# A change to a kernel

A Trainium2 kernel in Tile for eight cores. Each change is traced through the code before it is run; then its result is given, and at the end why.

## The inputs

From the reference program:

~~~python
D_MODEL = 1024
BATCH = 1
SEQ = 512
DEPTH = 2
CHUNK = 64
N_META = 16
N_MIXERS = 2
ATTN_WINDOW = 128
WINDOW_CHUNKS = ATTN_WINDOW // CHUNK
HEAD_DIM = 64
N_Q_HEADS = D_MODEL // HEAD_DIM
N_KV_HEADS = N_Q_HEADS // 4
GQA_GROUP = N_Q_HEADS // N_KV_HEADS
Q_DIM = N_Q_HEADS * HEAD_DIM
KV_DIM = N_KV_HEADS * HEAD_DIM
QKV_DIM = Q_DIM + 2 * KV_DIM
GLA_HEADS = 4
GLA_KEY_DIM = D_MODEL // 2
GLA_VAL_DIM = D_MODEL
GLA_DK = GLA_KEY_DIM // GLA_HEADS
GLA_DV = GLA_VAL_DIM // GLA_HEADS
GLA_GATE_RANK = 16
GLA_TAU = 16.0
GLA_IN_DIM = 2 * GLA_KEY_DIM + 2 * GLA_VAL_DIM + GLA_GATE_RANK
N_GROUPS = 4
EXPERTS_PER_GROUP = 4
N_EXPERTS = N_GROUPS * EXPERTS_PER_GROUP
TOP_K = 2
D_EXPERT = D_MODEL // 4
DEEPNORM_ALPHA = (2 * DEPTH) ** 0.25
DEEPNORM_BETA = (8 * DEPTH) ** -0.25
LN_EPS = 1e-5
RMS_EPS = 1e-6
N_ATTN_LAYERS = (DEPTH + 1) // 2
N_GLA_LAYERS = DEPTH // 2
kernel_name = "hybrid_swa_sink_gla_hier_moe_deepnorm"
_drawn_inputs = setup_float32
def setup_float32(seed: int = 0) -> dict:
    key = jax.random.key(0)
    ks = jax.random.split(key, 24)
    def w(k, shape, fan_in, gain=1.0):
        return jax.random.normal(k, shape, jnp.float32) * (fan_in ** -0.5) * gain
    na, ng = N_ATTN_LAYERS, N_GLA_LAYERS
    return {
        'x': jax.random.normal(ks[0], (BATCH, SEQ, D_MODEL), jnp.float32),
        'meta_tokens': jax.random.normal(ks[1], (N_META, D_MODEL), jnp.float32),
        'attn_w_in': w(ks[2], (na, D_MODEL, QKV_DIM), D_MODEL),
        'attn_sinks': 0.5 * jax.random.normal(ks[3], (na, N_Q_HEADS), jnp.float32),
        'attn_w_out': w(ks[4], (na, Q_DIM, D_MODEL), Q_DIM, DEEPNORM_BETA),
        'gla_w_in': w(ks[5], (ng, D_MODEL, GLA_IN_DIM), D_MODEL),
        'gla_w_gate_up': w(ks[6], (ng, GLA_GATE_RANK, GLA_KEY_DIM), GLA_GATE_RANK),
        'gla_b_gate': 0.1 * jax.random.normal(ks[7], (ng, GLA_KEY_DIM), jnp.float32),
        'gla_norm_g': 1.0 + 0.02 * jax.random.normal(ks[8], (ng, GLA_VAL_DIM), jnp.float32),
        'gla_w_out': w(ks[9], (ng, GLA_VAL_DIM, D_MODEL), GLA_VAL_DIM, DEEPNORM_BETA),
        'moe_w_group': w(ks[10], (DEPTH, D_MODEL, N_GROUPS), D_MODEL),
        'moe_b_group': 0.01 * jax.random.normal(ks[11], (DEPTH, N_GROUPS), jnp.float32),
        'moe_w_router': w(ks[12], (DEPTH, N_GROUPS, D_MODEL, EXPERTS_PER_GROUP), D_MODEL),
        'moe_b_router': 0.01 * jax.random.normal(ks[13], (DEPTH, N_GROUPS, EXPERTS_PER_GROUP), jnp.float32),
        'moe_w_gate': w(ks[14], (DEPTH, N_EXPERTS, D_MODEL, D_EXPERT), D_MODEL),
        'moe_w_up': w(ks[15], (DEPTH, N_EXPERTS, D_MODEL, D_EXPERT), D_MODEL),
        'moe_w_down': w(ks[16], (DEPTH, N_EXPERTS, D_EXPERT, D_MODEL), D_EXPERT, DEEPNORM_BETA),
        'ln_g': 1.0 + 0.02 * jax.random.normal(ks[17], (DEPTH, 2, D_MODEL), jnp.float32),
        'ln_b': 0.02 * jax.random.normal(ks[18], (DEPTH, 2, D_MODEL), jnp.float32),
    }
def setup_float32(seed=0):
    import zlib
    import numpy as np
    out = dict(_drawn_inputs(seed))
    spreads = {}
    factors = {'attn_sinks': 6.341,
     'gla_b_gate': 4.829,
     'gla_norm_g': 8.0,
     'moe_b_group': 5.502,
     'moe_b_router': 8.0}
    for name, (base, spread) in spreads.items():
        noise = np.random.default_rng([zlib.crc32(name.encode()), seed]).standard_normal(out[name].shape)
        drawn = base * np.exp(spread * noise) if base else spread * noise
        out[name] = __import__('jax').numpy.asarray(drawn.astype(out[name].dtype))
    for name, factor in factors.items():
        out[name] = (out[name] * factor).astype(out[name].dtype)
    return out
def setup_inputs():
    return {k: jnp.asarray(v).astype(jnp.bfloat16) for k, v in setup_float32(0).items()}
~~~

## The kernel

This version passes the check below. Parts that the changes do not touch are left out, as marked.

~~~python
# ... lines 1 to 3 stand in the diff
F32 = mybir.dt.float32
BF16 = mybir.dt.bfloat16
AF = mybir.ActivationFunctionType
ALU = mybir.AluOpType
AX = mybir.AxisListType
GROUPS = [list(range(8))]
D = 1024
KT = 8
T = 80
NM = 16
C = 20
ALPHA = 4.0 ** 0.25
LN_EPS = 1e-5
RMS_EPS = 1e-6
def input_shard_spec():
    return {}
def _tables():
# ... lines 21 to 25 left out
    dist = np.abs(qpos[:, :, None] - kpos[:, None, :])
    dist[:, :NM, NM:] = 1e9
    dist[0, :, T:] = 1e9
    m0 = np.zeros((8, 128, 2), np.float32)
    m0[0] = 1.0
    m0[:, NM:, 1] = 1.0
    m0[0, :, 1] = 1.0
    const = np.zeros((128, 3, 128), np.float32)
# ... lines 34 to 40 stand in the diff
    dist_t = nc.inline_tensor(dist_np, name="tab_dist")
    m0_t = nc.inline_tensor(m0_np, name="tab_m0")
    const_t = nc.inline_tensor(const_np, name="tab_const")
    slopes = [2.0 ** (-8.0 * (h + 1) / 16.0) for h in range(16)]
# ... lines 45 to 52 stand in the diff
        def mbank():
            return pm.tile([T, 512], F32, name="mx", tag="mx")
# ... lines 55 to 108 stand in the diff
            g_ = ap.tile([T, D], BF16, name=f"lng{i}")
            b_ = ap.tile([T, D], BF16, name=f"lnb{i}")
            sync(out=g_[:], in_=ins["ln_g"][i // 2, i % 2:i % 2 + 1, :].to_broadcast([T, D]))
            sync(out=b_[:], in_=ins["ln_b"][i // 2, i % 2:i % 2 + 1, :].to_broadcast([T, D]))
            lng_b[i] = g_
            lnb_b[i] = b_
        wg, wu, wd = {}, {}, {}
        def load_moe(i):
            pre = "s" if i else "t"
            for e in range(2):
                ts = []
                for j, (nm, kk) in enumerate((("moe_w_gate", KT), ("moe_w_up", KT), ("moe_w_down", 2))):
                    t = wp.tile([128, kk, 2048 // kk], BF16, name=f"m{i}{e}{j}", tag=f"{pre}{e * 3 + j}")
# ... lines 122 to 153 stand in the diff
        rb = ap.tile([T, 2, 2, 20], F32, name="rb")
        lnT = ap.tile([128, 76], F32, name="lnT")
        def setup_dve():
# ... lines 157 to 162 stand in the diff
                nc.gpsimd.tensor_tensor(out=gW[:, i], in0=wv[:, i], in1=gb, op=ALU.mult)
                nc.gpsimd.tensor_tensor(out=bW[:, i], in0=wv[:, i], in1=bb, op=ALU.mult)
                nc.vector.tensor_reduce(out=su[:, i, 0, :].rearrange("p (s n) -> p s n", n=4), in_=gW[:, i].rearrange("p s k n -> p s n k"), axis=AX.X, op=ALU.add)
                nc.vector.tensor_reduce(out=su[:, i, 1, :].rearrange("p (s n) -> p s n", n=4), in_=bW[:, i].rearrange("p s k n -> p s n k"), axis=AX.X, op=ALU.add)
            nc.vector.tensor_tensor(out=su[0:1, :, 1, :], in0=su[0:1, :, 1, :], in1=brow[:], op=ALU.add)
            return su
        def setup_pe(su):
            pb = bank([T, 80])
            nc.tensor.matmul(pb[:], lhsT=ones32[:, 0:T], rhs=su[:].rearrange("p i c n -> p (i c n)"), start=True, stop=True)
            nc.vector.tensor_copy(rb[:].rearrange("p i c n -> p (i c n)"), pb[:])
            pt = bank([128, 76], BF16)
            nc.tensor.transpose(pt[:], rows[:], identb[0:76, 0:76])
            nc.vector.tensor_copy(lnT[:], pt[:])
        def lg(idx, k):
            return lnT[:, idx * 8 + k:idx * 8 + k + 1]
        def lb(idx, k):
            return lnT[:, 32 + idx * 8 + k:33 + idx * 8 + k]
        def stats(mix):
            st = ap.tile([T, 2, 6], F32, name="ln_st")
            for n in range(2):
                nc.vector.bn_stats(out=st[:, n, :], in_=mix[n][:])
            mv = ap.tile([T, 2], F32, name="ln_mv")
            nc.vector.bn_aggr(out=mv[:], in_=st[:])
            rs = ap.tile([T, 1], F32, name="ln_rs")
# ... lines 187 to 195 stand in the diff
                nc.scalar.copy(r[:, n * 512:(n + 1) * 512], mix[n][:])
            return r
        def xhat(r, mv, rs, nmr):
            x = ap.tile([T, D], BF16, name="xhb")
# ... lines 200 to 209 stand in the diff
        def moe(i, mix, hout, after_dispatch, after_return):
# ... lines 211 to 235 stand in the diff
                nc.vector.tensor_reduce(out=gm[:], in_=lgt[:, 0:4], axis=AX.X, op=ALU.max)
                pen = mp.tile([T, 4], F32, name="pen")
                nc.vector.tensor_scalar(out=pen[:], in0=lgt[:, 0:4], scalar1=gm[:], scalar2=1.0, op0=ALU.is_ge, op1=ALU.subtract)
                em = mp.tile([T, 4, 4], F32, name="em")
                nc.vector.scalar_tensor_tensor(out=em[:], in0=pen[:, :, None].to_broadcast([T, 4, 4]), scalar=1e30, in1=lgt[:, 4:20].rearrange("p (g e) -> p g e", g=4), op0=ALU.mult, op1=ALU.add)
                emf = em[:].rearrange("p g e -> p (g e)")
                t8 = mp.tile([T, 8], F32, name="t8")
                nc.vector.max(out=t8[:], in_=emf)
# ... lines 244 to 250 stand in the diff
                iv = iota1[:].rearrange("p (s e) c -> p e s c", e=2)
                pv = posm[:].rearrange("p (s e) -> p e s", e=2)
                for e in range(2):
# ... lines 254 to 267 stand in the diff
                    for e in range(2):
                        cc.wait_inc(cc.sems[e], incs[e], acquire=[rcv[:, e]])
                ngm = mp.tile([T, 2], F32, name="ngm")
                nc.vector.tensor_scalar_mul(ngm[:, 0:1], gm[:], -1.0)
                nc.vector.tensor_scalar_mul(ngm[:, 1:2], t8[:, 0:1], -1.0)
                eg = mp.tile([T, 4], F32, name="eg")
                gs = mp.tile([T, 1], F32, name="gs")
# ... lines 275 to 288 left out
                for e in range(2):
                    nc.vector.tensor_tensor(out=dq[:, e].rearrange("p (s c) -> p s c", s=8), in0=dsp[:, e, :, 0:16], in1=wv[:, e, :, None].to_broadcast([T, 8, 16]), op=ALU.mult)
                    nc.vector.tensor_tensor(out=dq2[:, e].rearrange("p (s c) -> p s c", s=8), in0=dsp[:, e, :, 16:C], in1=wv[:, e, :, None].to_broadcast([T, 8, C - 16]), op=ALU.mult)
                pt = bank([128, 3, T], BF16)
                for e in range(2):
                    nc.tensor.transpose(pt[:, e, :], dq[:, e, :], identb[0:T, 0:T])
                nc.tensor.transpose(pt[0:64, 2, :], dq2[:].rearrange("p e c -> p (e c)"), identb[0:T, 0:T])
# ... lines 296 to 302 stand in the diff
                z2 = mp.tile([64, D], BF16, name=f"z2{i}")
                for e in range(2):
                    ha = mp.tile([128, 2, 128], BF16, name="ha", bufs=2)
                    hc = mp.tile([128, 2, 32], BF16, name="hc", bufs=2)
                    for ft in range(2):
                        pgt = bank([128, 8, C])
                        put = bank([128, 8, C])
# ... lines 310 to 319 left out
                    for n in range(2):
                        s = slice(n * 512, (n + 1) * 512)
                        pa = bank([128, 512])
                        pb = bank([64, 512])
                        for ft in range(2):
                            nc.tensor.matmul(pa[:], lhsT=ha[:, ft], rhs=wd[i, e][:, ft, s], start=(ft == 0), stop=(ft == 1))
                        for ft in range(2):
# ... lines 327 to 333 stand in the diff
                        o = slice(e * 32, e * 32 + 32)
                        a = cc.remote_dma_broadcast_einops(z1[:, e, :], y1[:, e, :], remote_sem=cc.sems[e], rearrange="R (S a) f -> S (R a) f", sizes={"a": 16})
                        b = cc.remote_dma_broadcast_einops(z2[o, :], y2[o, :], remote_sem=cc.sems[e], rearrange="R (S a) f -> S (R a) f", sizes={"a": 4})
                        incs.append(a + b)
                    cc.wait_inc(cc.sems[0], incs[0], acquire=[z1[:, 0, :], z2[0:32, :]])
# ... lines 339 to 344 stand in the diff
                    s = slice(n * 512, (n + 1) * 512)
                    nc.tensor.matmul(out[n][:], lhsT=dwT[:, 1, :], rhs=z1[:, 1, s], start=False, stop=False)
                    last = nc.tensor.matmul(out[n][:], lhsT=dwT[0:64, 2, :], rhs=z2[:, s], start=False, stop=True)
                after_return(last)
                return out
        def after(dmas, inst):
            for d in dmas:
                tc.add_manual_dep(d.ins, inst.ins.name, mybir.DependencyInfo(mybir.DependencyClass.Sync, mybir.DependencyReason.DATA), reason="bulk load behind the exchange")
# ... lines 353 to 358 stand in the diff
            for k in range(4):
                kk = q * 4 + k
                nc.tensor.transpose(pb[:, k, 0:T], xm[:, kk * 128:(kk + 1) * 128], identb[0:T, 0:T])
                nc.tensor.transpose(pb[:, k, T:144], xp[:, kk * 128:(kk + 1) * 128], identb[0:64, 0:64])
            if q == 0:
                nc.vector.tensor_copy(xT[:, 0:4, :], pb[:])
            else:
# ... lines 366 to 374 stand in the diff
                nc.tensor.matmul(pk[:], lhsT=wK[:, k, j * 128:(j + 1) * 128], rhs=xT[:, k, :], start=(k == 0), stop=(k == KT - 1))
            for b in range(2):
# ... lines 377 to 389 stand in the diff
        rden = at.tile([T, 16], F32, name="rden")
# ... lines 391 to 434 stand in the diff
            ov = osb[:].rearrange("p h d -> p (h d)")
            for j in range(2):
                k = q * 2 + j
                nc.tensor.transpose(pb[:, j, :], ov[:, k * 128:(k + 1) * 128], identb[0:T, 0:T])
            nc.vector.tensor_copy(oT[:, q * 2:q * 2 + 2], pb[:])
# ... lines 440 to 460 stand in the diff
        gw = {}
        giw = ins["gla_w_in"][0]
        def gated_cols(lo, n, name, inst):
            w = wp.tile([128, KT, n], BF16, name=name, tag=name)
            d = sync(out=w[:], in_=giw[:, lo:lo + n].rearrange("(k p) n -> p k n", p=128))
            after([d], inst)
            gw[name] = w
        w_gu = ap.tile([16, 512], BF16, name="w_gu")
# ... lines 469 to 506 stand in the diff
                for k in range(KT):
                    nc.tensor.matmul(p[:, h, :], lhsT=w[:, k, h * 128:(h + 1) * 128], rhs=hT[:, k, :], start=(k == 0), stop=(k == KT - 1))
            return p
        def proj_tok(w):
            p = bank([T, 512])
            for k in range(KT):
                nc.tensor.matmul(p[:], lhsT=hT[:, k, :], rhs=w[:, k, :], start=(k == 0), stop=(k == KT - 1))
# ... lines 514 to 574 left out
        pq2 = proj_T(gw["gq"], 4)
        qd = gp.tile([128, 4, T], BF16, name="qd")
        nc.vector.scalar_tensor_tensor(out=qd[:], in0=pq2[:], scalar=128.0 ** -0.5, in1=edec[:], op0=ALU.mult, op1=ALU.mult)
        pA = bank([T, 4, T])
        for h in range(4):
            nc.tensor.matmul(pA[:, h, :], lhsT=kib[:, h, :], rhs=qd[:, h, :], start=True, stop=True)
        aT = gp.tile([T, 4, T], BF16, name="aT")
# ... lines 582 to 588 stand in the diff
        nc.gpsimd.memset(stb[:, 0, :], 0.0)
        nc.scalar.copy(stb[:, 1, :], msr[:, 0, 0:128])
        for j in range(1, 7):
            prev = stt[:, j, :] if j > 1 else msr[:, 0, 0:128]
            nc.vector.scalar_tensor_tensor(out=stt[:, j + 1, :], in0=prev, scalar=dr[:, j:j + 1], in1=msr[:, j, 0:128], op0=ALU.mult, op1=ALU.add)
            nc.scalar.copy(stb[:, j + 1, :], stt[:, j + 1, :])
# ... lines 595 to 607 stand in the diff
        for q in range(2):
            po = bank([128, 2, 2, T])
            for hh in range(2):
# ... lines 611 to 641 stand in the diff
        u = fp.tile([T, D], F32, name="u")
        for n in range(2):
            s = slice(n * 512, (n + 1) * 512)
            nc.vector.scalar_tensor_tensor(out=u[:, s], in0=y2[n][:], scalar=mv[:, 0:1], in1=lng_b[3][:, s], op0=ALU.subtract, op1=ALU.mult)
            nc.vector.scalar_tensor_tensor(out=fin[:, s], in0=u[:, s], scalar=rs[:], in1=lnb_b[3][:, s], op0=ALU.mult, op1=ALU.add)
        allo = [fp.tile([64, 8, 512], BF16, name=f"allo{n}") for n in range(2)]
        with tc.collective(replica_groups=GROUPS, shared_outs=[a[:] for a in allo], sems=2) as cc:
            incs = [cc.remote_dma_broadcast_einops(allo[n][:], fin[NM:T, n * 512:(n + 1) * 512], remote_sem=cc.sems[n], repeat="R p f -> S p R f") for n in range(2)]
# ... lines 650 to 654 left out
~~~

## The check

Each version is built for the chip and then run in the instruction-level simulator with its race detector on. The run must end, and the outputs must be finite and agree with the reference within bounds. A version can fail by a data race, a semaphore race, a deadlock, NaN or inf, wrong values, a read of memory that it has not written, or a refusal by the build. The simulator fills memory that was never written with NaN and refuses most reads of bytes that still belong to an earlier tile. Tile gives a tile its slot at its first write; tiles of one tag take their slots in the order in which the code first writes them, while other ready work may be reordered; a deadlock over slots is found when the kernel is built. The race detector takes semaphore waits and drains, with what follows from them, as order. Queue order serves between TensorE's matmuls and transposes, except in the row-tile case below; on another engine it does not order a compute instruction's write after an earlier compute instruction's read, whatever the distance. It also counts as data races, when nothing orders them, two engines on one PSUM bank and 32-partition quadrant, reads included; two matmuls from different row tiles of one tiling mode into one bank and quadrant; and two Pool instructions in which different Q7 cores both read or both write the same 16 partitions, the cores being counted from each operand's start partition. A wait on an engine's compute instruction covers its earlier compute instructions. Most reads of SBUF or PSUM bytes last written under another tensor's name are refused, padding included.

## Change 1, to the kernel above

~~~diff
--- before.py
+++ after.py
@@ -1,3 +1,4 @@
+import ml_dtypes
 import numpy as np
 import concourse.bass as bass
 from concourse import mybir
@@ -34,7 +35,7 @@
     const[:, 0] = np.eye(128)
     const[:, 1] = np.triu(np.ones((128, 128)), 1)
     const[:, 2] = np.triu(np.ones((128, 128)), 0)
-    return dist.astype(np.float32), m0, const
+    return dist.astype(np.float32), m0, const.astype(ml_dtypes.bfloat16)
 def kernel(tc, ins, outs):
     nc = tc.nc
     dist_np, m0_np, const_np = _tables()
@@ -45,8 +46,10 @@
     with (
         tc.tile_pool(name="wts", bufs=1) as wp,
         tc.tile_pool(name="act", bufs=1) as ap,
-        tc.tile_pool(name="ps", bufs=6, space=bass.MemoryType.PSUM) as pp,
+        tc.tile_pool(name="ps", bufs=5, space=bass.MemoryType.PSUM) as pp,
         tc.tile_pool(name="psm", bufs=2, space=bass.MemoryType.PSUM) as pm,
+        tc.tile_pool(name="psw", bufs=1, space=bass.MemoryType.PSUM) as pw,
+        tc.manual_schedule(),
     ):
         def bank(shape, dt=F32):
             return pp.tile(shape, dt, name="bk", tag="bk")
@@ -55,54 +58,62 @@
         pid = nc.sync.partition_id()
         prev0 = ((pid + 7) % 8) * 64
         sync = nc.sync.dma_start
+        def cols(src, lo, n, name, tag=None):
+            w = wp.tile([128, KT, n], BF16, name=name, tag=tag or name)
+            sync(out=w[:], in_=src[:, lo:lo + n].rearrange("(k p) n -> p k n", p=128))
+            return w
+        warm_in = ap.tile([128, 512], BF16, name="warm_in")
+        nc.vector.memset(warm_in[:], 0.0)
+        warm_out = pw.tile([128, 512], F32, name="warm_out")
+        def warm(n):
+            for _ in range(n):
+                nc.tensor.matmul(warm_out[:], lhsT=warm_in[:, 0:128], rhs=warm_in[:], start=True, stop=True)
+        awi = ins["attn_w_in"][0]
         xm = ap.tile([T, D], BF16, name="xm")
         xp = ap.tile([64, D], BF16, name="xp")
         dist = ap.tile([T, 144], F32, name="dist")
         m0 = ap.tile([128, 2], F32, name="m0")
-        cst = ap.tile([128, 3, 128], F32, name="cst")
+        cstb = ap.tile([128, 3, 128], BF16, name="cstb")
         sinkb = ap.tile([T, 16], BF16, name="sinkb")
-        nc.scalar.dma_start(out=cst[:], in_=const_t[:, :, :])
+        nc.scalar.dma_start(out=cstb[:], in_=const_t[:, :, :])
         nc.scalar.dma_start(out=xm[0:NM, :], in_=ins["meta_tokens"][:, :])
         nc.scalar.dma_start(out=sinkb[:], in_=ins["attn_sinks"][0:1, :].to_broadcast([T, 16]))
+        wK = cols(awi, 1024, 256, "wK", "s0")
         sync(out=xm[NM:T, :], in_=ins["x"][0, bass.ds(pid * 64, 64), :])
         sync(out=xp[:], in_=ins["x"][0, bass.ds(prev0, 64), :])
-        def cols(src, lo, n, name, tag=None):
-            w = wp.tile([128, KT, n], BF16, name=name, tag=tag or name)
-            sync(out=w[:], in_=src[:, lo:lo + n].rearrange("(k p) n -> p k n", p=128))
-            return w
-        awi = ins["attn_w_in"][0]
-        wK = cols(awi, 1024, 256, "wK", "s0")
         sync(out=dist[:], in_=dist_t[bass.ds(pid, 1), :, :].rearrange("o p k -> (o p) k"))
         wV = cols(awi, 1280, 256, "wV", "s1")
-        wQ = [cols(awi, 0, 256, "wQ0", "s2")]
+        wQ = [cols(awi, 0, 256, "wQ0", "s2"), cols(awi, 256, 256, "wQ1", "s3")]
         sync(out=m0[:], in_=m0_t[bass.ds(pid, 1), :, :].rearrange("o p k -> (o p) k"))
-        wr = ap.tile([128, 2, 5, 32], BF16, name="wr")
-        sync(out=wr[:, :, 0, :], in_=ins["moe_w_group"].rearrange("i (p k) n -> p i (k n)", p=128))
-        for i in range(2):
-            sync(out=wr[:, i, 1:5, :], in_=ins["moe_w_router"][i].rearrange("g (p k) n -> p g (k n)", p=128))
-        wQ.append(cols(awi, 256, 256, "wQ1", "s3"))
-        g8 = ap.tile([128, 2, 2, 8], BF16, name="g8")
-        sync(out=g8[:, 0], in_=ins["ln_g"][:, 0, :].rearrange("i (p k) -> p i k", p=128))
-        sync(out=g8[:, 1], in_=ins["ln_b"][:, 0, :].rearrange("i (p k) -> p i k", p=128))
-        brow = ap.tile([1, 2, 20], BF16, name="brow")
-        sync(out=brow[:, :, 0:4], in_=ins["moe_b_group"][None, :, :])
-        sync(out=brow[:, :, 4:20], in_=ins["moe_b_router"].rearrange("i g e -> i (g e)")[None, :, :])
-        rows = ap.tile([76, 128], BF16, name="rows")
-        sync(out=rows[0:32, :], in_=ins["ln_g"].rearrange("i j (k p) -> (i j k) p", p=128))
-        sync(out=rows[32:64, :], in_=ins["ln_b"].rearrange("i j (k p) -> (i j k) p", p=128))
-        sync(out=rows[64:72, :], in_=ins["gla_norm_g"].rearrange("i (k p) -> (i k) p", p=128))
-        sync(out=rows[72:76, :], in_=ins["gla_b_gate"].rearrange("i (k p) -> (i k) p", p=128))
         for q in range(2, 4):
             wQ.append(cols(awi, q * 256, 256, f"wQ{q}", f"s{q + 2}"))
-        wAO = []
         def load_rows(src, name):
             out = []
             for q in range(4):
                 w = wp.tile([128, 2, D], BF16, name=f"{name}{q}", tag=f"ao{q}")
-                sync(out=w[:], in_=src[q * 256:(q + 1) * 256, :].rearrange("(k p) n -> p k n", p=128))
+                d = sync(out=w[:], in_=src[q * 256:(q + 1) * 256, :].rearrange("(k p) n -> p k n", p=128))
                 out.append(w)
-            return out
-        wAO = load_rows(ins["attn_w_out"][0], "wAO")
+                if q == 0:
+                    first = d
+            return out, first
+        wAO, _ = load_rows(ins["attn_w_out"][0], "wAO")
+        wr = ap.tile([128, 2, 5, 32], BF16, name="wr")
+        g8 = ap.tile([128, 2, 2, 8], BF16, name="g8")
+        brow = ap.tile([1, 2, 20], BF16, name="brow")
+        rows = ap.tile([76, 128], BF16, name="rows")
+        pool_loads = [
+            lambda: nc.gpsimd.dma_start(out=wr[:, :, 0, :], in_=ins["moe_w_group"].rearrange("i (p k) n -> p i (k n)", p=128)),
+            lambda: nc.gpsimd.dma_start(out=wr[:, 0, 1:5, :], in_=ins["moe_w_router"][0].rearrange("g (p k) n -> p g (k n)", p=128)),
+            lambda: nc.gpsimd.dma_start(out=wr[:, 1, 1:5, :], in_=ins["moe_w_router"][1].rearrange("g (p k) n -> p g (k n)", p=128)),
+            lambda: nc.gpsimd.dma_start(out=g8[:, 0], in_=ins["ln_g"][:, 0, :].rearrange("i (p k) -> p i k", p=128)),
+            lambda: nc.gpsimd.dma_start(out=g8[:, 1], in_=ins["ln_b"][:, 0, :].rearrange("i (p k) -> p i k", p=128)),
+            lambda: nc.gpsimd.dma_start(out=brow[:, :, 0:4], in_=ins["moe_b_group"][None, :, :]),
+            lambda: nc.gpsimd.dma_start(out=brow[:, :, 4:20], in_=ins["moe_b_router"].rearrange("i g e -> i (g e)")[None, :, :]),
+            lambda: nc.gpsimd.dma_start(out=rows[0:32, :], in_=ins["ln_g"].rearrange("i j (k p) -> (i j k) p", p=128)),
+            lambda: nc.gpsimd.dma_start(out=rows[32:64, :], in_=ins["ln_b"].rearrange("i j (k p) -> (i j k) p", p=128)),
+            lambda: nc.gpsimd.dma_start(out=rows[64:72, :], in_=ins["gla_norm_g"].rearrange("i (k p) -> (i k) p", p=128)),
+            lambda: nc.gpsimd.dma_start(out=rows[72:76, :], in_=ins["gla_b_gate"].rearrange("i (k p) -> (i k) p", p=128)),
+        ]
         lng_b = [None] * 4
         lnb_b = [None] * 4
         def load_ln(i):
@@ -122,32 +133,30 @@
                     sync(out=t[:], in_=ins[nm][i, bass.ds(pid * 2 + e, 1), :, :].rearrange("o (k p) f -> p (o k) f", p=128))
                     ts.append(t)
                 wg[i, e], wu[i, e], wd[i, e] = ts
+        load_ln(0)
         load_moe(0)
-        load_ln(0)
-        load_ln(1)
-        ident = cst[:, 0, :]
-        identb = ap.tile([128, 128], BF16, name="identb")
-        nc.vector.tensor_copy(identb[:], cst[:, 0, :])
-        ustrict = ap.tile([T, T], BF16, name="ustrict")
-        nc.gpsimd.tensor_copy(ustrict[:], cst[0:T, 1, 0:T])
-        iota1 = ap.tile([T, 16, C], F32, name="iota1")
-        nc.gpsimd.iota(iota1[:], pattern=[[0, 16], [1, C]], base=1, channel_multiplier=0, allow_small_or_imprecise_dtypes=True)
-        ones32 = ap.tile([128, 128], F32, name="ones32")
-        nc.gpsimd.memset(ones32[:], 1.0)
-        onesb = ap.tile([128, 128], BF16, name="onesb")
-        nc.gpsimd.memset(onesb[:], 1.0)
-        neghalf = ap.tile([128, 4 * T], F32, name="neghalf")
-        nc.gpsimd.memset(neghalf[:], -0.5)
+        identb = cstb[:, 0, :]
+        ustrict = cstb[0:T, 1, 0:T]
+        dum = ap.tile([1, 2], F32, name="dum")
+        nc.gpsimd.memset(dum[:], 1.0)
         alI = ap.tile([T, T], F32, name="alI")
-        nc.gpsimd.tensor_scalar(out=alI[:], in0=cst[0:T, 0, 0:T], scalar1=ALPHA, scalar2=None, op0=ALU.mult)
+        nc.gpsimd.tensor_scalar(out=alI[:], in0=cstb[0:T, 0, 0:T], scalar1=ALPHA, scalar2=None, op0=ALU.mult)
         alH = ap.tile([T, T], BF16, name="alH")
         nc.gpsimd.tensor_copy(alH[:], alI[:])
         alL = ap.tile([T, T], BF16, name="alL")
         nc.gpsimd.tensor_tensor(out=alL[:], in0=alI[:], in1=alH[:], op=ALU.subtract)
+        pool_loads[0]()
+        pool_loads[1]()
+        pool_loads[3]()
+        pool_loads[4]()
+        pool_loads[2]()
+        cst = ap.tile([128, 3, 128], F32, name="cst")
+        ident = cst[:, 0, :]
+        iota1 = ap.tile([T, 16, C], F32, name="iota1")
+        ones32 = ap.tile([128, 128], F32, name="ones32")
+        onesb = ap.tile([128, 128], BF16, name="onesb")
+        neghalf = ap.tile([128, 4], F32, name="neghalf")
         sink = ap.tile([T, 16], F32, name="sink")
-        nc.vector.tensor_copy(sink[:], sinkb[:])
-        dum = ap.tile([1, 2], F32, name="dum")
-        nc.gpsimd.memset(dum[:], 0.0)
         def preload(func):
             nc.scalar.activation(out=dum[:, 1:2], in_=dum[:, 0:1], func=func)
         gW = ap.tile([128, 2, 5, 8, 4], F32, name="gW")
@@ -157,6 +166,10 @@
             wv = wr[:].rearrange("p i s (k n) -> p i s k n", n=4)
             bW = ap.tile([128, 2, 5, 8, 4], F32, name="bW")
             su = ap.tile([128, 2, 2, 20], F32, name="su")
+            nc.gpsimd.memset(ones32[:], 1.0)
+            nc.gpsimd.memset(onesb[:], 1.0)
+            nc.gpsimd.memset(neghalf[:], -0.5)
+            nc.gpsimd.iota(iota1[:], pattern=[[0, 16], [1, C]], base=1, channel_multiplier=0, allow_small_or_imprecise_dtypes=True)
             for i in range(2):
                 gb = g8[:, 0, i, None, :, None].to_broadcast([128, 5, 8, 4])
                 bb = g8[:, 1, i, None, :, None].to_broadcast([128, 5, 8, 4])
@@ -187,9 +200,11 @@
             ve = ap.tile([T, 1], F32, name="ln_ve")
             nc.vector.tensor_scalar(out=ve[:], in0=mv[:, 1:2], scalar1=LN_EPS, scalar2=None, op0=ALU.add)
             nc.gpsimd.tensor_tensor(out=rs[:], in0=ve[:], in1=neghalf[0:T, 0:1], op=ALU.pow)
+            return mv, rs
+        def neg_mean(mv, rs):
             nmr = ap.tile([T, 1], F32, name="ln_nmr")
             nc.vector.scalar_tensor_tensor(out=nmr[:], in0=mv[:, 0:1], scalar=-1.0, in1=rs[:], op0=ALU.mult, op1=ALU.mult)
-            return mv, rs, nmr
+            return nmr
         def copy_r(mix):
             r = ap.tile([T, D], F32, name="ln_r")
             for n in range(2):
@@ -200,10 +215,14 @@
             nc.vector.tensor_scalar(out=x[:, 0:512], in0=r[:, 0:512], scalar1=mv[:, 0:1], scalar2=rs[:], op0=ALU.subtract, op1=ALU.mult)
             nc.scalar.activation(out=x[:, 512:1024], in_=r[:, 512:1024], func=AF.Identity, scale=rs[:], bias=nmr[:])
             return x
-        def full_h(idx, r, mv, rs, out):
-            nc.gpsimd.tensor_scalar(out=out[:], in0=r[:], scalar1=mv[:, 0:1], scalar2=rs[:], op0=ALU.subtract, op1=ALU.mult)
-            nc.gpsimd.tensor_tensor(out=out[:], in0=out[:], in1=lng_b[idx][:], op=ALU.mult)
-            nc.gpsimd.tensor_tensor(out=out[:], in0=out[:], in1=lnb_b[idx][:], op=ALU.add)
+        def center(idx, r, mv):
+            for n in range(2):
+                s = slice(n * 512, (n + 1) * 512)
+                nc.vector.scalar_tensor_tensor(out=r[:, s], in0=r[:, s], scalar=mv[:, 0:1], in1=lng_b[idx][:, s], op0=ALU.subtract, op1=ALU.mult)
+        def finish_h(idx, r, rs, out):
+            for n in range(2):
+                s = slice(n * 512, (n + 1) * 512)
+                nc.vector.scalar_tensor_tensor(out=out[:, s], in0=r[:, s], scalar=rs[:], in1=lnb_b[idx][:, s], op0=ALU.mult, op1=ALU.add)
         def residual(mix, h):
             for n in range(2):
                 nc.tensor.matmul(mix[n][:], lhsT=alI[:], rhs=h[:, n * 512:(n + 1) * 512], start=True, stop=False)
@@ -211,25 +230,29 @@
             idx = 2 * i
             with tc.tile_pool(name=f"moe{i}", bufs=1, reuse_waits="tile") as mp:
                 r = copy_r(mix)
-                mv, rs, nmr = stats(mix)
+                mv, rs = stats(mix)
+                warm(4)
                 xt = mp.tile([128, KT, T], F32, name="xt")
+                u = mp.tile([T, D], F32, name="u")
                 rv = r[:].rearrange("t (p k) -> t p k", k=8)
                 for q in range(2):
                     pb = bank([128, 4, T])
                     for k in range(4):
                         nc.tensor.transpose(pb[:, k, :], rv[:, :, q * 4 + k], ident[0:T, 0:T])
-                    if q == 0:
-                        nc.scalar.copy(xt[:, 0:4, :], pb[:])
-                    else:
-                        nc.vector.tensor_copy(xt[:, 4:8, :], pb[:])
+                    nc.scalar.copy(xt[:, q * 4:q * 4 + 4, :], pb[:])
+                warm(2)
+                for n in range(2):
+                    s = slice(n * 512, (n + 1) * 512)
+                    nc.vector.scalar_tensor_tensor(out=u[:, s], in0=r[:, s], scalar=mv[:, 0:1], in1=lng_b[idx][:, s], op0=ALU.subtract, op1=ALU.mult)
                 pl = bank([T, 20])
                 for k in range(KT):
                     nc.tensor.matmul(pl[:].rearrange("p (s n) -> p s n", n=4), lhsT=xt[:, k, :], rhs=gW[:, i, :, k, :], start=(k == 0), stop=(k == KT - 1))
+                warm(4)
+                nmr = neg_mean(mv, rs)
                 c1 = mp.tile([T, 20], F32, name="c1")
                 nc.vector.scalar_tensor_tensor(out=c1[:], in0=rb[:, i, 0, :], scalar=nmr[:], in1=rb[:, i, 1, :], op0=ALU.mult, op1=ALU.add)
                 xb = ap.tile([T, D], BF16, name="xhb")
-                nc.scalar.activation(out=xb[:, 512:1024], in_=r[:, 512:1024], func=AF.Identity, scale=rs[:], bias=nmr[:])
-                nc.scalar.activation(out=xb[:, 0:512], in_=r[:, 0:512], func=AF.Identity, scale=rs[:], bias=nmr[:])
+                finish_h(idx, u, rs, xb)
                 lgt = mp.tile([T, 20], F32, name="lgt")
                 nc.vector.scalar_tensor_tensor(out=lgt[:], in0=pl[:], scalar=rs[:], in1=c1[:], op0=ALU.mult, op1=ALU.add)
                 gm = mp.tile([T, 1], F32, name="gm")
@@ -244,7 +267,8 @@
                 sel = mp.tile([T, 16], BF16, name="sel")
                 nc.vector.tensor_scalar(out=sel[:], in0=emf, scalar1=t8[:, 1:2], scalar2=m0[0:T, 1:2], op0=ALU.is_ge, op1=ALU.mult)
                 pq = bank([T, 16])
-                nc.tensor.matmul(pq[:], lhsT=ustrict[:], rhs=sel[:], start=True, stop=True)
+                nc.tensor.matmul(pq[:], lhsT=ustrict, rhs=sel[:], start=True, stop=True)
+                warm(3)
                 posm = mp.tile([T, 16], F32, name="posm")
                 nc.vector.scalar_tensor_tensor(out=posm[:], in0=pq[:], scalar=1.0, in1=sel[:], op0=ALU.add, op1=ALU.mult)
                 dsp = mp.tile([T, 2, 8, C], BF16, name="dsp")
@@ -254,14 +278,17 @@
                     nc.vector.tensor_tensor(out=dsp[:, e], in0=iv[:, e], in1=pv[:, e, :, None].to_broadcast([T, 8, C]), op=ALU.is_equal)
                 snd = mp.tile([128, 2, 8, KT, C], BF16, name="snd")
                 rcv = mp.tile([128, 2, 8, KT, C], BF16, name=f"rcv{i}")
+                snv = snd[:].rearrange("p e s k c -> p e k s c")
                 for e in range(2):
-                    for k in range(KT):
-                        pg = bank([128, 8, C])
-                        nc.tensor.matmul(pg[:].rearrange("p s c -> p (s c)"), lhsT=xb[:, k * 128:(k + 1) * 128], rhs=dsp[:, e].rearrange("p s c -> p (s c)"), start=True, stop=True)
-                        if k % 2 == 0:
-                            nc.scalar.activation(out=snd[:, e, :, k, :], in_=pg[:], func=AF.Identity, scale=lg(idx, k), bias=lb(idx, k))
+                    for j, (lo, hi) in enumerate(((0, 3), (3, 6), (6, 8))):
+                        pg = bank([128, 3, 8 * C])
+                        for k in range(lo, hi):
+                            nc.tensor.matmul(pg[:, k - lo, :], lhsT=xb[:, k * 128:(k + 1) * 128], rhs=dsp[:, e].rearrange("p s c -> p (s c)"), start=True, stop=True)
+                        src = pg[:, 0:hi - lo, :].rearrange("p k (s c) -> p k s c", c=C)
+                        if (e + j) % 2 == 0:
+                            nc.scalar.copy(snv[:, e, lo:hi], src)
                         else:
-                            nc.vector.tensor_scalar(out=snd[:, e, :, k, :], in0=pg[:], scalar1=lg(idx, k), scalar2=lb(idx, k), op0=ALU.mult, op1=ALU.add)
+                            nc.vector.tensor_copy(snv[:, e, lo:hi], src)
                 f = "p s k c -> p s (k c)"
                 with tc.collective(replica_groups=GROUPS, shared_outs=[rcv[:]], sems=2) as cc:
                     incs = [cc.remote_dma_broadcast_einops(rcv[:, e].rearrange(f), snd[:, e].rearrange(f), remote_sem=cc.sems[e], rearrange="R p S f -> S p R f") for e in range(2)]
@@ -296,7 +323,8 @@
                 dwT = mp.tile([128, 3, T], BF16, name="dwT")
                 nc.vector.tensor_copy(dwT[:, 0:2, :], pt[:, 0:2, :])
                 nc.vector.tensor_copy(dwT[0:64, 2, :], pt[0:64, 2, :])
-                full_h(idx, r, mv, rs, hout)
+                finish_h(idx, u, rs, hout)
+                warm(6)
                 y1 = mp.tile([128, 2, D], BF16, name="y1")
                 y2 = mp.tile([64, D], BF16, name="y2")
                 z1 = mp.tile([128, 2, D], BF16, name=f"z1{i}")
@@ -327,7 +355,7 @@
                             nc.tensor.matmul(pb[o, :], lhsT=hc[:, ft], rhs=wd[i, e][:, ft, s], start=(ft == 0), stop=(ft == 1))
                         nc.vector.tensor_copy(y1[:, e, s], pa[:])
                         nc.scalar.copy(y2[o, s], pb[o, :])
-                preload(AF.Exp)
+                preload(AF.Ln)
                 with tc.collective(replica_groups=GROUPS, shared_outs=[z1[:], z2[:]], sems=2) as cc:
                     incs = []
                     for e in range(2):
@@ -339,6 +367,7 @@
                     cc.wait_inc(cc.sems[1], incs[1], acquire=[z1[:, 1, :], z2[32:64, :]])
                 out = [mbank(), mbank()]
                 residual(out, hout)
+                warm(2)
                 for n in range(2):
                     nc.tensor.matmul(out[n][:], lhsT=dwT[:, 0, :], rhs=z1[:, 0, n * 512:(n + 1) * 512], start=False, stop=False)
                 for n in range(2):
@@ -353,6 +382,8 @@
         attn_cm = tc.tile_pool(name="attn", bufs=1, reuse_waits="tile")
         at = attn_cm.__enter__()
         preload(AF.Exp)
+        warm(8)
+        nc.vector.tensor_copy(sink[:], sinkb[:])
         xT = at.tile([128, KT, 144], BF16, name="xT")
         for q in range(2):
             pb = bank([128, 4, 144], BF16)
@@ -366,9 +397,14 @@
                 nc.scalar.copy(xT[:, 4:8, :], pb[:])
         bias = at.tile([T, 16, 144], F32, name="bias")
         for h in range(16):
-            nc.gpsimd.tensor_scalar(out=bias[:, h, :], in0=dist[:], scalar1=-slopes[h], scalar2=None, op0=ALU.mult)
+            eng = nc.vector if h < 5 else nc.gpsimd
+            eng.tensor_scalar(out=bias[:, h, :], in0=dist[:], scalar1=-slopes[h], scalar2=None, op0=ALU.mult)
+            if h >= 9 and h < 15:
+                pool_loads[h - 4]()
+        warm(2)
         kT = at.tile([128, 4, 144], BF16, name="kT")
-        v = at.tile([72, 2, 256], BF16, name="v")
+        v = at.tile([72, 2, 4, 65], BF16, name="v")
+        nc.gpsimd.memset(v[:, :, :, 64:65], 1.0)
         for j in range(2):
             pk = bank([128, 144])
             for k in range(KT):
@@ -377,13 +413,12 @@
                 src = pk[b * 64:b * 64 + 64, :]
                 nc.vector.tensor_copy(kT[0:64, 2 * j + b, :], src)
                 nc.scalar.copy(kT[64:128, 2 * j + b, :], src)
-        pv = bank([72, 2, 256])
+        pv = bank([72, 2, 4, 64])
         for b in range(2):
             for k in range(KT):
-                nc.tensor.matmul(pv[:, b, :], lhsT=xT[:, k, b * 72:(b + 1) * 72], rhs=wV[:, k, :], start=(k == 0), stop=(k == KT - 1))
-        nc.vector.tensor_copy(v[:], pv[:])
+                nc.tensor.matmul(pv[:, b], lhsT=xT[:, k, b * 72:(b + 1) * 72], rhs=wV[:, k, :], start=(k == 0), stop=(k == KT - 1))
+        nc.vector.tensor_copy(v[:, :, :, 0:64], pv[:])
         prob = at.tile([T, 16, 144], BF16, name="prob")
-        sums = at.tile([T, 16], F32, name="sums")
         mx = at.tile([T, 16], F32, name="mx")
         negm = at.tile([T, 16], F32, name="negm")
         es = at.tile([T, 16], F32, name="es")
@@ -391,44 +426,47 @@
         pT = at.tile([72, 16, 2, T], BF16, name="pT")
         osb = at.tile([T, 16, 64], BF16, name="osb")
         oT = at.tile([128, KT, T], BF16, name="oT")
-        def scores(q):
+        qTs = {}
+        def queries(q):
             pq = bank([128, 2, T])
             for m in range(2):
                 for k in range(KT):
                     nc.tensor.matmul(pq[:, m, :], lhsT=wQ[q][:, k, m * 128:(m + 1) * 128], rhs=xT[:, k, 0:T], start=(k == 0), stop=(k == KT - 1))
-            qT = at.tile([128, 2, T], BF16, name="qT", bufs=2)
-            nc.scalar.activation(out=qT[:], in_=pq[:], func=AF.Copy, scale=0.125)
+            qTs[q] = at.tile([128, 2, T], BF16, name="qT", bufs=3)
+            nc.scalar.activation(out=qTs[q][:], in_=pq[:], func=AF.Copy, scale=0.125)
+        def scores(q):
             gs = slice(q * 4, q * 4 + 4)
             sb = at.tile([T, 4, 144], F32, name="sb", bufs=2)
             for half in range(2):
                 ps = bank([T, 2, 144])
                 o = slice(half * 64, half * 64 + 64)
                 for jj in range(2):
-                    nc.tensor.matmul(ps[:, jj, :], lhsT=qT[o, jj, :], rhs=kT[o, q, :], start=True, stop=True)
+                    nc.tensor.matmul(ps[:, jj, :], lhsT=qTs[q][o, jj, :], rhs=kT[o, q, :], start=True, stop=True)
                 for jj in range(2):
                     h = q * 4 + half + 2 * jj
                     nc.vector.tensor_tensor_reduce(out=sb[:, half + 2 * jj, :], in0=ps[:, jj, :], in1=bias[:, h, :], scale=1.0, scalar=sink[:, h:h + 1], op0=ALU.add, op1=ALU.max, accum_out=mx[:, h:h + 1])
             nc.vector.tensor_scalar_mul(negm[:, gs], mx[:, gs], -1.0)
             for hh in range(4):
                 h = q * 4 + hh
-                nc.scalar.activation(out=prob[:, h, :], in_=sb[:, hh, :], func=AF.Exp, bias=negm[:, h:h + 1], accum_out=sums[:, h:h + 1])
+                nc.scalar.activation(out=prob[:, h, :], in_=sb[:, hh, :], func=AF.Exp, bias=negm[:, h:h + 1])
             nc.vector.tensor_tensor(out=es[:, gs], in0=sink[:, gs], in1=negm[:, gs], op=ALU.add)
             nc.scalar.activation(out=es[:, gs], in_=es[:, gs], func=AF.Exp)
-            nc.vector.tensor_tensor(out=rden[:, gs], in0=es[:, gs], in1=sums[:, gs], op=ALU.add)
-            nc.vector.reciprocal(rden[:, gs], rden[:, gs])
-        def values(q):
+        def flip(q):
             pb = bank([72, 4, 2, T], BF16)
             for hh in range(4):
                 for b in range(2):
                     nc.tensor.transpose(pb[:, hh, b, :], prob[:, q * 4 + hh, b * 72:(b + 1) * 72], identb[0:T, 0:T])
             nc.vector.tensor_copy(pT[:, q * 4:q * 4 + 2], pb[:, 0:2])
             nc.scalar.copy(pT[:, q * 4 + 2:q * 4 + 4], pb[:, 2:4])
-            po = bank([T, 4, 64])
+        def values(q):
+            po = bank([T, 4, 65])
             for hh in range(4):
                 for b in range(2):
-                    nc.tensor.matmul(po[:, hh, :], lhsT=pT[:, q * 4 + hh, b, :], rhs=v[:, b, q * 64:q * 64 + 64], start=(b == 0), stop=(b == 1))
+                    nc.tensor.matmul(po[:, hh, :], lhsT=pT[:, q * 4 + hh, b, :], rhs=v[:, b, q, :], start=(b == 0), stop=(b == 1))
             gs = slice(q * 4, q * 4 + 4)
-            nc.vector.tensor_tensor(out=osb[:, gs, :], in0=po[:], in1=rden[:, gs, None].to_broadcast([T, 4, 64]), op=ALU.mult)
+            nc.vector.tensor_tensor(out=rden[:, gs], in0=es[:, gs], in1=po[:, :, 64], op=ALU.add)
+            nc.vector.reciprocal(rden[:, gs], rden[:, gs])
+            nc.vector.tensor_tensor(out=osb[:, gs, :], in0=po[:, :, 0:64], in1=rden[:, gs, None].to_broadcast([T, 4, 64]), op=ALU.mult)
         mix = [mbank(), mbank()]
         def project(q):
             pb = bank([128, 2, T], BF16)
@@ -440,21 +478,32 @@
             for n in range(2):
                 for j in range(2):
                     nc.tensor.matmul(mix[n][:], lhsT=oT[:, q * 2 + j, :], rhs=wAO[q][:, j, n * 512:(n + 1) * 512], start=False, stop=(q == 3 and j == 1))
-        scores(0)
-        su = setup_dve()
-        scores(1)
-        values(0)
-        setup_pe(su)
-        scores(2)
-        values(1)
-        scores(3)
-        values(2)
+        queries(0)
         for n in range(2):
             for w, st_ in ((alH, True), (alL, False)):
                 nc.tensor.matmul(mix[n][:], lhsT=w[:], rhs=xm[:, n * 512:(n + 1) * 512], start=st_, stop=False)
+        scores(0)
+        queries(1)
+        warm(2)
+        su = setup_dve()
+        scores(1)
+        flip(0)
+        queries(2)
+        warm(2)
+        scores(2)
+        values(0)
+        flip(1)
+        queries(3)
+        setup_pe(su)
+        nc.gpsimd.tensor_copy(cst[:], cstb[:])
+        scores(3)
+        values(1)
         project(0)
+        flip(2)
+        values(2)
+        project(1)
+        flip(3)
         values(3)
-        project(1)
         project(2)
         project(3)
         attn_cm.__exit__(None, None, None)
@@ -469,38 +518,46 @@
         w_gu32 = ap.tile([16, 512], F32, name="w_gu32")
         def load_gla1(inst):
             gated_cols(3072, 16, "gl", inst)
-            after([sync(out=w_gu[:], in_=ins["gla_w_gate_up"][0])], inst)
+            sync(out=w_gu[:], in_=ins["gla_w_gate_up"][0])
             gated_cols(512, 512, "gk", inst)
             gated_cols(1024, 512, "gv0", inst)
             gated_cols(1536, 512, "gv1", inst)
+            load_ln(1)
         def load_gla2(inst):
             gated_cols(0, 512, "gq", inst)
             gated_cols(2048, 512, "gr0", inst)
             gated_cols(2560, 512, "gr1", inst)
-            gw["go"] = load_rows(ins["gla_w_out"][0], "wGO")
+        def load_gla3(inst):
+            gw["go"], d = load_rows(ins["gla_w_out"][0], "wGO")
+            after([d], inst)
+            load_ln(2)
+            load_moe(1)
+            load_ln(3)
         h1 = ap.tile([T, D], F32, name="h1")
         y = moe(0, mix, h1, load_gla1, load_gla2)
-        nc.gpsimd.tensor_copy(w_gu32[:], w_gu[:])
         h2 = ap.tile([T, D], F32, name="h2")
         r = copy_r(y)
-        mv, rs, nmr = stats(y)
+        mv, rs = stats(y)
+        nmr = neg_mean(mv, rs)
         xb = xhat(r, mv, rs, nmr)
+        warm(5)
+        nc.gpsimd.tensor_copy(w_gu32[:], w_gu[:])
         gla_cm = tc.tile_pool(name="gla", bufs=1, reuse_waits="tile")
         gp = gla_cm.__enter__()
         hT = gp.tile([128, KT, T], BF16, name="hT")
         pb = bank([128, KT, T], BF16)
         for k in range(KT):
             nc.tensor.transpose(pb[:, k, :], xb[:, k * 128:(k + 1) * 128], identb[0:T, 0:T])
+        warm(3)
         for k in range(KT):
-            if k % 2 == 0:
+            if k in (0, 2, 4, 5, 7):
                 nc.vector.tensor_scalar(out=hT[:, k, :], in0=pb[:, k, :], scalar1=lg(1, k), scalar2=lb(1, k), op0=ALU.mult, op1=ALU.add)
             else:
                 nc.scalar.activation(out=hT[:, k, :], in_=pb[:, k, :], func=AF.Identity, scale=lg(1, k), bias=lb(1, k))
-        full_h(1, r, mv, rs, h2)
         smask = gp.tile([128, T], F32, name="smask")
-        nc.vector.tensor_copy(smask[:], ones32[:, 0:T])
-        nc.vector.tensor_copy(smask[:, NM:NM + 1], m0[:, 0:1])
-        caus = cst[0:T, 2, 0:T]
+        nc.gpsimd.memset(smask[:], 1.0)
+        nc.gpsimd.tensor_copy(smask[:, NM:NM + 1], m0[:, 0:1])
+        caus = cstb[0:T, 2, 0:T]
         def proj_T(w, n):
             p = bank([128, n, T])
             for h in range(n):
@@ -582,7 +639,6 @@
         nc.vector.scalar_tensor_tensor(out=aT[:], in0=pA[:], scalar=3e38, in1=caus[:, None, :].to_broadcast([T, 4, T]), op0=ALU.min, op1=ALU.mult)
         dr = gp.tile([128, 8], F32, name="dr")
         nc.scalar.activation(out=dr[:], in_=msr32[:, :, 64], func=AF.Exp, scale=1.0 / 16)
-        preload(AF.Silu)
         stt = gp.tile([128, 8, 128], F32, name="stt")
         stb = gp.tile([128, 8, 128], BF16, name="stb")
         stg = gp.tile([128, 8, 128], BF16, name="stg")
@@ -595,13 +651,20 @@
         with tc.collective(replica_groups=GROUPS, shared_outs=[stg[:]], sems=1) as cc:
             inc = cc.remote_dma_broadcast_einops(stg[:], stb[:], remote_sem=cc.sems[0], rearrange="R p S f -> S p R f")
             cc.wait_inc(cc.sems[0], inc, acquire=[stg[:]])
+        preload(AF.Silu)
+        center(1, r, mv)
+        finish_h(1, r, rs, h2)
         gate = gp.tile([128, 8, T], F32, name="gate")
         for n in range(2):
             pr = proj_T(gw[f"gr{n}"], 4)
             nc.scalar.activation(out=gate[:, n * 4:n * 4 + 4, :], in_=pr[:], func=AF.Silu)
-            nc.gpsimd.tensor_tensor(out=gate[:, n * 4:n * 4 + 4, :], in0=gate[:, n * 4:n * 4 + 4, :], in1=lnT[:, 64 + n * 4:68 + n * 4, None].to_broadcast([128, 4, T]), op=ALU.mult)
+            nc.vector.tensor_tensor(out=gate[:, n * 4:n * 4 + 4, :], in0=gate[:, n * 4:n * 4 + 4, :], in1=lnT[:, 64 + n * 4:68 + n * 4, None].to_broadcast([128, 4, T]), op=ALU.mult)
+        preload(AF.Ln)
         mix2 = [mbank(), mbank()]
         residual(mix2, h2)
+        warm(3)
+        eps = gp.tile([128, 1], F32, name="eps")
+        nc.gpsimd.memset(eps[:], RMS_EPS)
         sq = gp.tile([128, 4, 2, T], BF16, name="sq")
         u0 = gp.tile([128, 4, 2, T], F32, name="u0")
         pos = []
@@ -611,31 +674,30 @@
                 h = q * 2 + hh
                 for j in range(2):
                     nc.tensor.matmul(po[:, hh, j, :], lhsT=vt[:, h * 256 + j * 128:h * 256 + (j + 1) * 128], rhs=aT[:, h, :], start=True, stop=False)
-                    nc.tensor.matmul(po[:, hh, j, :], lhsT=stg[:, 2 * h + j, :], rhs=qd[:, h, :], start=False, stop=True)
+                    lm = nc.tensor.matmul(po[:, hh, j, :], lhsT=stg[:, 2 * h + j, :], rhs=qd[:, h, :], start=False, stop=True)
             nc.scalar.activation(out=sq[:, 2 * q:2 * q + 2], in_=po[:], func=AF.Square)
             nc.vector.tensor_tensor(out=u0[:, 2 * q:2 * q + 2], in0=po[:], in1=gate[:].rearrange("p (h j) t -> p h j t", j=2)[:, 2 * q:2 * q + 2], op=ALU.mult)
+            if q == 0:
+                load_gla3(lm)
         og = gp.tile([128, 4, 2, T], BF16, name="og")
         ms = gp.tile([128, 4, T], F32, name="ms")
+        warm(2)
         for q in range(2):
             pss = bank([128, 2, T])
             hs = slice(2 * q, 2 * q + 2)
             for j in range(2):
                 nc.tensor.matmul(pss[:], lhsT=onesb[:], rhs=sq[:, hs, j, :], start=(j == 0), stop=(j == 1))
-            nc.vector.tensor_scalar(out=ms[:, hs, :], in0=pss[:], scalar1=1.0 / 256, scalar2=RMS_EPS, op0=ALU.mult, op1=ALU.add)
-            nc.gpsimd.tensor_tensor(out=ms[:, hs, :], in0=ms[:, hs, :], in1=neghalf[:, 0:2 * T].rearrange("p (h t) -> p h t", h=2), op=ALU.pow)
+            nc.scalar.activation(out=ms[:, hs, :], in_=pss[:], func=AF.Ln, scale=1.0 / 256, bias=eps[:])
+            nc.scalar.activation(out=ms[:, hs, :], in_=ms[:, hs, :], func=AF.Exp, scale=-0.5)
             nc.vector.tensor_tensor(out=og[:, hs], in0=u0[:, hs], in1=ms[:, hs, None, :].to_broadcast([128, 2, 2, T]), op=ALU.mult)
-        preload(AF.Exp)
-        last = None
+        warm(3)
         for n in range(2):
             for k in range(KT):
-                last = nc.tensor.matmul(mix2[n][:], lhsT=og[:, k // 2, k % 2, :], rhs=gw["go"][k // 2][:, k % 2, n * 512:(n + 1) * 512], start=False, stop=(k == KT - 1))
+                nc.tensor.matmul(mix2[n][:], lhsT=og[:, k // 2, k % 2, :], rhs=gw["go"][k // 2][:, k % 2, n * 512:(n + 1) * 512], start=False, stop=(k == KT - 1))
         gla_cm.__exit__(None, None, None)
-        load_ln(2)
-        load_moe(1)
-        load_ln(3)
         h3 = ap.tile([T, D], F32, name="h1")
         y2 = moe(1, mix2, h3, lambda i_: None, lambda i_: None)
-        mv, rs, nmr = stats(y2)
+        mv, rs = stats(y2)
         fin_cm = tc.tile_pool(name="finp", bufs=1, reuse_waits="tile")
         fp = fin_cm.__enter__()
         fin = fp.tile([T, D], BF16, name="fin")
~~~

### Trace

1. Hunks, in order.
- Constants are shipped as bf16; `ps` goes from 6 to 5 slots; `psw` (one slot) and `tc.manual_schedule()` are added.
- Loads are reordered. `warm_in` and `warm_out` are new. Router, LN-row and bias loads become `pool_loads` on Pool. `identb` and `ustrict` are views of `cstb`. `cst`, `iota1`, `ones32`, `onesb` and `neghalf` are written later, and `neghalf` shrinks to 4 columns.
- `stats` returns two values. `neg_mean` now computes `nmr`, and `center` and `finish_h` replace `full_h`.
- MoE: new `u`; `xb` is the full LN output; the gather uses banks `[128, 3, 8 * C]` and plain copies.
- Attention: five bias heads go to VectorE, `v` gains a ones column, `sums` goes, and `queries`/`flip` split off.
- GLA: load order, `smask`, `center` in place, Ln/Exp instead of pow, `load_gla3`.

2. PSUM capacity and shapes. Slots are 5 + 2 + 1 = 8 banks. `pg` is 3·160·4 = 1920 B, `pv` is 2·4·64·4 = 2048 B, `po` is 4·65·4 = 1040 B, and `warm_out` is 2048 B. Each fits one 2 KiB bank.

3. Can five slots deadlock where six did not? In program order a sixth tile needs one of the five before it released.
- `queries` holds one bank until its ACT copy; `scores` holds two until the reduces; `flip` one; `values` one; `project` one, copied at once.
- Gather trips are (0,3), (3,6), (6,8) for e = 0 and 1. Each `pg` is copied before the next is created.
- The expert loop creates `pgt`, `put`, then `pa`, `pb`: at most four between consumers.
- `po` in the GLA loop is read by Square and the multiply in the same trip; `pss` is read by Ln in its own trip.
No printed place keeps six live. Lines 514 to 574 are left out and are not judged.

4. Warm-up matmuls. VectorE memsets all of `warm_in` before any `warm`. `warm_out` is written only by TensorE at one full-row position and never read. Queue order serves those writes, and no other engine enters that bank.

5. Late constants: who writes before the first read?
- `cstb`: the ACT DMA, ahead of `alI`, the transposes and `caus`.
- `ones32`, `onesb`, `neghalf`, `iota1`: inside `setup_dve()`, which is called before `setup_pe(su)`, whose matmul is the first to use `ones32`. `neghalf[0:T, 0:1]` is first read in `stats`, later still; the 2·T-wide use went with pow.
- `cst`: `nc.gpsimd.tensor_copy(cst[:], cstb[:])` precedes `moe(0, ...)`, where `ident[0:T, 0:T]` is first used. Zeros and ones are exact in bf16.

6. Are all eleven `pool_loads` issued? 0, 1, 3, 4 and 2 are called directly. In the bias loop h = 9 gives 5, h = 10 gives 6, and h = 14 gives 10. So `brow` (5, 6) and `rows` (7 to 10) are issued before `setup_dve` and `setup_pe`. All are bf16 to bf16, and the Trainium skill's DMA page allows plain copies from the GpSimd queue.

7. Attention. `v` is `[72, 2, 4, 65]`: Pool writes column 64 and VectorE columns 0 to 63, so `v[:, b, q, :]` is written in full.
- `po[:, :, 64]` is the sum of the bf16 probabilities, and adding `es` gives the denominator `[T, 4]`. That matches the old accumulator up to rounding.
- `nc.tensor.matmul(pv[:, b], ...)` writes `[72, 4, 64]` from a `[128, 256]` moving operand. Both cover 256 elements in the same contiguous order. The Trainium skill does not say that the ranks must match, so a builder check here is the open point.
- Half 0 and half 1 use different row tiles, but each has its own `ps`. The order scores(3), values(1), project(0), flip(2), values(2), project(1), flip(3), values(3) puts each producer ahead of its consumer. `qT` has three slots and at most two are live.

8. `mix` now starts early: n = 0 and n = 1 each begin with `alH`, start=True, in their own `mx` banks. No other start=True enters those banks before project(3), so nothing clears the group's bits.

9. MoE values. `u = (r - mean) * g`, then `u * rs + b` is both `xb` and `hout`.
- The old path applied g and b after the gather. For a selected token the result is the same. For an empty slot the result was b and is now 0; the one-hot `dsp` gives that slot no combine weight.
- `snv[:, e, lo:hi]` is `[128, 3, 8, 20]`, or `[128, 2, 8, 20]` for (6,8), matching `src`. The six copies together fill `snd`.
- The routing logits still come from `xt`, `gW`, `rb`, `rs` and `nmr`; `neg_mean` runs before `c1`.

10. LN rows and loads. `load_ln(0)` precedes moe(0); `load_ln(1)` is in `load_gla1`, before `center(1, r, mv)`; `load_ln(2)`, `load_moe(1)` and `load_ln(3)` are in `load_gla3`, called at q == 0, before moe(1).
- Could the sync queue block itself? The first `wGO` DMA waits on `lm`, which needs `stg`, `aT`, `vt` and `qd`. Their weights stand earlier on the queue, behind dispatch or `last`. Nothing `lm` needs is queued behind the wait.
- Tags s0 to s5 held wK, wV and wQ, whose last reads are in attention; ao0 to ao3 were last read in project(0) to project(3). Each slot is 4096 B.
- `w_gu` lost its manual wait, but its tile is fresh and `w_gu32` reads it through a tracked dependency.

11. `center` writes `r` in place after the `xhat` readers, which include ACT. That is a write after another engine's read, and Tile tracks it on tile `r`. `mv` and `rs` keep their contents until moe(1) calls `stats`. `h2` is complete before `residual(mix2, h2)`.

12. GLA. `eps` is memset before Ln. `pss` is a sum of squares, so Ln receives a value of at least about 1e-6, and Exp with scale -0.5 gives the inverse root. `smask` is memset and then copied into on Pool, both from partition 0, so each partition has the same core. `caus` is now bf16; its printed use is in1 of a VectorE instruction, which may mix dtypes.

13. Space. `u` adds 4096 B to the MoE pool, `warm_in` 1024 B and `cstb` 768 B, against `identb`, `ustrict` and the old `neghalf` width removed. With weights near 112 KiB, `act` near 49 KiB and MoE near 33 KiB, the sum is about 194 KiB, well under 208 KiB.

14. Weighing. No traced place gives a certain fault. Remaining doubts are the rank of `pv[:, b]`, banks in the unseen GLA lines, and builder behaviour under manual scheduling. The riskiest new access is the late `cst`, closed by `nc.gpsimd.tensor_copy(cst[:], cstb[:])` ahead of `moe(0, ...)`. The forecast is a pass.

Verdict before the run: it passes the check (chance of passing: 77 in 100).

### Result

The version passed the check.

## Why change 1 passed

A near version produced NaN or inf:

~~~text
concourse.bass_interp.WorkerFailure: Worker process crashed during simulation: 1 (exit code 1), 2 (exit code 1), 3 (exit code 1), 4 (exit code 1), 5 (exit code 1), 6 (exit code 1), 7 (exit code 1), 8 (exit code 1)
Worker 1 raised bass_rust.NonfiniteError: dt.float32@dum_169_set:[[2, 1], [1, 1]]_acted has 1 nonfinite elements, 100%
(The other workers' errors are in this exception's `raised`, and on stderr.)
~~~

From that version to this one:

~~~diff
--- before.py
+++ after.py
@@ -139,5 +139,5 @@
         ustrict = cstb[0:T, 1, 0:T]
         dum = ap.tile([1, 2], F32, name="dum")
-        nc.gpsimd.memset(dum[:], 0.0)
+        nc.gpsimd.memset(dum[:], 1.0)
         alI = ap.tile([T, T], F32, name="alI")
         nc.gpsimd.tensor_scalar(out=alI[:], in0=cstb[0:T, 0, 0:T], scalar1=ALPHA, scalar2=None, op0=ALU.mult)
~~~

The easiest place to break is a scratch tile. `preload(func)` runs `nc.scalar.activation(out=dum[:, 1:2], in_=dum[:, 0:1], func=func)`, so every preloaded function is evaluated on whatever `dum[:, 0:1]` holds. Before the change the printed preloads were Exp and Silu, both finite at 0, and the tile was filled with 0.0. The change adds `preload(AF.Ln)` in `moe` and again after the gate loop, and ln(0) is minus infinity. The line that keeps this right is `nc.gpsimd.memset(dum[:], 1.0)`: ln(1) is 0, and Exp and Silu of 1 are finite.

The near version differs only in that memset, with 0.0, and its run stopped with a nonfinite element in `dum`. The message names the tile but not the instruction; the first `preload(AF.Ln)`, in the first MoE layer, is likely. The deciding rule comes from the message: a nonfinite result of an activation is an error, even in a tile whose result nothing printed reads. The other printed Ln, on `pss`, has its argument kept positive by `bias=eps[:]` after `nc.gpsimd.memset(eps[:], RMS_EPS)`. No chip run is shown.

The trace in hindsight. The trace reached the pass without closing the real risk: step 1 leaves out the new memset value and both `preload(AF.Ln)` calls, step 12 tests Ln only on `pss`, and step 14 ranks the late `cst` as the riskiest access. Nothing in it tests what `dum` holds. The result settles the doubts left open: the builder accepted `pv[:, b]` as the output of a 256-element matmul, and five `ps` slots did not deadlock under `tc.manual_schedule()`. Step 3 left lines 514 to 574 unjudged, and its count for the expert loop spans lines that were also left out.

To carry over. When a table preload is switched to a function with a singular point, such as Ln at 0, check the value its dummy input holds, because the simulator rejects a nonfinite result of an activation even in scratch.
